# A change to a kernel

A Trainium2 kernel in Tile. Each change is traced through the code before it is run; then its result is given, and at the end why.

## The inputs

From the reference program:

~~~python
D_MODEL = 1024
BATCH = 1
SEQ = 256
DEPTH = 2
GRID_W = 64
BLOCK_Q = 128
EPS = 1e-6
N_BRANCH = 4
A_HEADS = 4
A_DH = 128
A_WIDTH = A_HEADS * A_DH
A_CHUNK = 128
A_CONV = 3
B_HEADS = 8
B_KV = 2
B_DH = 64
B_WIDTH = B_HEADS * B_DH
ROPE_THETA = 10000.0
C_HEADS = 8
C_DH = 64
C_WIDTH = C_HEADS * C_DH
C_WIN_R = 8
C_WIN_C = 16
D_HEADS = 4
D_DH = 64
D_DV = 2 * D_DH
D_WIDTH = D_HEADS * D_DV
D_FF = ((8 * D_MODEL + 3 * 256 - 1) // (3 * 256)) * 256
SPLIT_SIZES = (
    A_WIDTH, A_WIDTH, A_WIDTH, A_WIDTH, 4 * A_HEADS,
    B_WIDTH, B_KV * B_DH, B_KV * B_DH,
    C_WIDTH, C_WIDTH, C_WIDTH,
    2 * D_HEADS * D_DH, 2 * D_HEADS * D_DH, D_WIDTH,
    N_BRANCH * D_MODEL,
)
D_IN = sum(SPLIT_SIZES)
kernel_name = "hybrid_mlstm_gqa_natten_diffattn_encoder"
F32 = jnp.float32
_drawn_inputs = setup_inputs
def setup_inputs(seed: int = 0) -> dict:
    key = jax.random.key(seed)
    ks = jax.random.split(key, 26)
    L = DEPTH
    nrm = lambda k, shape, scale: jax.random.normal(k, shape, F32) * scale
    gain = lambda k, shape: 1.0 + 0.02 * jax.random.normal(k, shape, F32)
    fb = jnp.linspace(3.0, 6.0, A_HEADS, dtype=F32)
    zh = jnp.zeros((A_HEADS,), F32)
    gate_offset = jnp.concatenate([zh, fb, zh, fb])
    return {
        "x": jax.random.normal(ks[0], (BATCH, SEQ, D_MODEL), F32),
        "norm1_g": gain(ks[1], (L, D_MODEL)),
        "w_in": nrm(ks[2], (L, D_MODEL, D_IN), D_MODEL ** -0.5),
        "a_conv_w": nrm(ks[3], (L, A_CONV, 2 * A_WIDTH), A_CONV ** -0.5),
        "a_gate_bias": gate_offset[None] + nrm(ks[4], (L, 4 * A_HEADS), 0.1),
        "a_norm_g": gain(ks[5], (L, A_WIDTH)),
        "b_qnorm_g": gain(ks[6], (L, B_DH)),
        "b_knorm_g": gain(ks[7], (L, B_DH)),
        "c_rpb": nrm(ks[8], (L, C_HEADS, 2 * C_WIN_R - 1, 2 * C_WIN_C - 1), 0.02),
        "d_lambda_q1": nrm(ks[9], (L, D_DH), 0.1),
        "d_lambda_k1": nrm(ks[10], (L, D_DH), 0.1),
        "d_lambda_q2": nrm(ks[11], (L, D_DH), 0.1),
        "d_lambda_k2": nrm(ks[12], (L, D_DH), 0.1),
        "d_subln_g": gain(ks[13], (L, D_DV)),
        "w_up_a": nrm(ks[14], (L, A_WIDTH, D_MODEL), A_WIDTH ** -0.5),
        "w_up_b": nrm(ks[15], (L, B_WIDTH, D_MODEL), B_WIDTH ** -0.5),
        "w_up_c": nrm(ks[16], (L, C_WIDTH, D_MODEL), C_WIDTH ** -0.5),
        "w_up_d": nrm(ks[17], (L, D_WIDTH, D_MODEL), D_WIDTH ** -0.5),
        "w_out": nrm(ks[18], (L, D_MODEL, D_MODEL), D_MODEL ** -0.5),
        "norm2_g": gain(ks[19], (L, D_MODEL)),
        "w_ffn_gate": nrm(ks[20], (L, D_MODEL, D_FF), D_MODEL ** -0.5),
        "w_ffn_up": nrm(ks[21], (L, D_MODEL, D_FF), D_MODEL ** -0.5),
        "w_ffn_down": nrm(ks[22], (L, D_FF, D_MODEL), D_FF ** -0.5),
        "final_g": gain(ks[23], (D_MODEL,)),
    }
def setup_inputs(seed=0):
    import zlib
    import numpy as np
    out = dict(_drawn_inputs(seed))
    spreads = {}
    factors = {'a_norm_g': 6.042,
     'b_qnorm_g': 8.0,
     'b_knorm_g': 8.0,
     'c_rpb': 36.891,
     'd_lambda_q1': 4.439,
     'd_subln_g': 4.54,
     'norm2_g': 3.0,
     'final_g': 8.415}
    for name, (base, spread) in spreads.items():
        noise = np.random.default_rng([zlib.crc32(name.encode()), seed]).standard_normal(out[name].shape)
        drawn = base * np.exp(spread * noise) if base else spread * noise
        out[name] = jnp.asarray(drawn.astype(out[name].dtype))
    for name, factor in factors.items():
        out[name] = (out[name] * factor).astype(out[name].dtype)
    return out
~~~

## The kernel

This version passes the check below. Parts that the changes do not touch are left out, as marked.

~~~python
import math
from contextlib import ExitStack
import numpy as np
import concourse.bass as bass
import concourse.tile as tile
from concourse import mybir
from concourse.masks import make_identity
from concourse._compat import with_exitstack
F32 = mybir.dt.float32
F32R = mybir.dt.float32r
BF16 = mybir.dt.bfloat16
AF = mybir.ActivationFunctionType
ALU = mybir.AluOpType
AX = mybir.AxisListType
L = 2
S = 256
D = 1024
DFF = 2816
NFB = DFF // 256
EPS = 1e-6
NEG = -1e30
DEBUG = False
LIMIT = 3
O_AQ, O_AK, O_AV, O_AO, O_AG = 0, 512, 1024, 1536, 2048
O_BQ, O_BK, O_BV = 2064, 2576, 2704
O_CQ, O_CK, O_CV = 2832, 3344, 3856
O_DQ, O_DK, O_DV = 4368, 4880, 5392
O_GL = 5904
BRANCHES = ("a", "d", "b", "c")
GATE_SLOT = {"a": 0, "b": 1, "c": 2, "d": 3}
P_AGB, P_NG = 0, 16
P_QN, P_QS, P_KN, P_KS = 528, 592, 656, 720
P_L = 784
P_SUB = 1040
P_W = 1168
C_G1, C_G2, C_CONV = 0, 8, 16
C_W = 40
K_COS, K_SIN, K_TRI, K_CM = 0, 128, 256, 640
K_W = 704
def unit_order():
    o = []
    for n in ("aq", "ak", "av", "dq", "dk", "dv", "bq"):
        o += [("in", n, 0), ("in", n, 1)]
    o += [("bkv", 0, 0)]
    for n in ("cq", "ck", "cv", "ao"):
        o += [("in", n, 0), ("in", n, 1)]
    for b in BRANCHES:
        gates = [[("in", "g%s%d" % (b, c), 0), ("in", "g%s%d" % (b, c), 1)] for c in (0, 1)]
        ups = [[("up", b, c)] for c in (0, 1)]
        o += sum([gates[0], ups[0], gates[1], ups[1]] if b == BRANCHES[-1] else gates + ups, [])
    for kh in (0, 1):
        for c in (0, 1):
            o += [("wo", kh, c)]
    for j in range(NFB):
        o += [("gu", j, 0), ("gu", j, 1)]
        if 1 <= j < NFB - 1:
            o += [("dn", j - 1, 0)]
    o += [("dn", NFB - 2, 0), ("dn", NFB - 1, 0)]
    return o
NU = len(unit_order())
class Res:
    def __init__(self, tiles):
        self.free = list(tiles)
        self.pend = []
        self.n = len(tiles)
    def ok(self, n=1):
        return len(self.free) >= n
    def get(self):
        return self.free.pop(0)
    def put(self, *ts):
        self.pend += ts
    def flush(self):
        self.free += self.pend
        self.pend = []
@with_exitstack
def trunk(ctx: ExitStack, tc, x_in, wts, wag, par, parc, cst, dist, t2w, fg, out):
    nc = tc.nc
    V, A, G, T = nc.vector, nc.scalar, nc.gpsimd, nc.tensor
    order = unit_order()
    pool = ctx.enter_context(tc.tile_pool(name="sb", bufs=1))
    psp = ctx.enter_context(tc.tile_pool(name="ps", bufs=1, space=bass.MemoryType.PSUM))
    def sb(name, shape, dt=F32):
        return pool.tile(shape, dt, name=name, tag=name)
    dense = [psp.tile([128, 512], F32, name="pd%d" % i, tag="pd%d" % i) for i in range(3)]
    PS = Res([psp.tile([128, 512], F32, name="pa%d" % i, tag="pa%d" % i) for i in range(5)])
    W2 = Res([sb("w2_%d" % i, [128, 528]) for i in range(7)])
    K4 = Res([sb("k4_%d" % i, [128, 1024]) for i in range(6)])
    QK = Res([sb("qk_%d" % i, [128, 1024]) for i in range(4)])
    VV = Res([sb("vv_%d" % i, [128, 1032]) for i in range(3)])
    YT = Res([sb("yt_%d" % i, [128, 2, 4, S], F32R) for i in range(3)])
    T2 = Res([sb("t2_%d" % i, [128, 2, 384]) for i in range(2)])
    SM = Res([sb("sm_%d" % i, [128, 16]) for i in range(8)])
    everyres = [PS, W2, K4, QK, VV, YT, T2, SM]
    ident = sb("ident", [128, 128])
    make_identity(nc, ident)
    cs = sb("cs", [128, K_W])
    mA = sb("mA", [128, 384])
    alibi = sb("alibi", [128, 4, 384], BF16)
    mhalf = sb("mhalf", [128, 20])
    lnsc = sb("lnsc", [128, 1])
    x = sb("x", [128, 2, D])
    xT = sb("xT", [128, 2, 8, S], F32R)
    acc = sb("acc", [128, 2, D])
    pt = sb("pt", [128, P_W])
    pc2 = [sb("pc%d" % i, [128, C_W]) for i in range(L)]
    rope = sb("rope", [128, 4, 2, 64])
    rowz = sb("rowz", [128, 2, 2, 36])
    iz = sb("iz", [128, 2, 36])
    wagr = sb("wagr", [128, 128])
    wagh = sb("wagh", [128, 128], F32R)
    wagl = sb("wagl", [128, 128], F32R)
    NRAW, NHL = 3, 3
    raw = [sb("raw%d" % i, [128, 1024]) for i in range(NRAW)]
    whi = [sb("whi%d" % i, [128, 2048], F32R) for i in range(NHL)]
    wlo = [sb("wlo%d" % i, [128, 2048], F32R) for i in range(NHL)]
    with tc.manual_schedule():
        tasks = []
        pending = []
        state = {"load": 0, "split": 0.0, "bank": 0, "u": 0, "live": 0}
        total_units = L * NU
        def load_next():
            u = state["load"]
            if u < 2 * total_units:
                nc.sync.dma_start(raw[u % NRAW], wts[u // 2][:, (u % 2) * 1024:(u % 2 + 1) * 1024])
                state["load"] += 1
        def split_half():
            s = state["split"]
            u, h = int(s), int((s - int(s)) * 2)
            if u >= total_units or u >= state["live"] + NHL:
                return
            sl = slice(h * 1024, (h + 1) * 1024)
            r, hi, lo = raw[(2 * u + h) % NRAW], whi[u % NHL], wlo[u % NHL]
            A.activation(hi[:, sl], r, AF.Copy)
            V.tensor_tensor(lo[:, sl], r, hi[:, sl].bitcast(F32), op=ALU.subtract)
            state["split"] = s + 0.5
            load_next()
        def step_tasks(limit):
            n = 0
            for t in list(tasks):
                try:
                    idle = next(t)
                except StopIteration:
                    tasks.remove(t)
                    continue
                if not idle:
                    n += 1
                    if n >= limit:
                        break
            return n
        def flush():
            for r in everyres:
                r.flush()
        def slot(split=True, limit=LIMIT):
            flush()
            now = [p for p in pending if p[0] <= 0]
            rest = [(p[0] - 1, p[1]) for p in pending if p[0] > 0]
            pending[:] = rest
            for _, f in now:
                f()
            step_tasks(limit)
            if split:
                split_half()
        def later(f, d=1):
            pending.append((d, f))
        def until(cond):
            n = 0
            while not cond():
                slot(split=False, limit=8)
                n += 1
                assert n < 400, "stuck"
            if n and DEBUG:
                import traceback
                print("wait", n, "at unit", state["u"], order[(state["u"]) % NU], traceback.extract_stack()[-2].lineno)
        def bank():
            b = dense[state["bank"] % 3]
            state["bank"] += 1
            return b
        def unit(kind, a, b, keep=0):
            u = state["u"]
            state["live"] = u - keep
            assert order[u % NU] == (kind, a, b), (order[u % NU], kind, a, b)
            while state["split"] < u + 1:
                split_half()
            state["u"] = u + 1
            return whi[u % NHL], wlo[u % NHL]
        def mm3(ps, lh, ll, rh, rl, start, stop):
            T.matmul(ps, lh, rh, start=start, stop=False)
            T.matmul(ps, lh, rl, start=False, stop=False)
            T.matmul(ps, ll, rh, start=False, stop=stop)
        def tsl(t):
            return slice(t * 128, (t + 1) * 128)
        def x_ready(half):
            until(lambda: bnd["cnt"] >= 4 * bnd["i"] - 2 + 2 * half)
        def in512(name, evac):
            ps = (bank(), bank())
            for half in (0, 1):
                x_ready(half)
                hi, lo = unit("in", name, half)
                for t in (0, 1):
                    for k in range(4):
                        kt = half * 4 + k
                        w = slice(k * 512, (k + 1) * 512)
                        mm3(ps[t], xT[:, 0, kt, tsl(t)], xT[:, 1, kt, tsl(t)],
                            hi[:, w], lo[:, w], kt == 0, kt == 7)
                    if half == 1:
                        later(lambda t=t: evac(t, ps[t]))
                    slot()
        def split_psum(src, hi, lo):
            A.activation(hi, src, AF.Copy)
            V.tensor_tensor(lo, src, hi.bitcast(F32), op=ALU.subtract)
        def rsq(o, i, n):
            G.tensor_tensor(o, i, mhalf[:, :n], op=ALU.pow)
        xv = x_in.rearrange("(t p) d -> p t d", p=128)
        nc.scalar.dma_start(x[:, :, 0:512], xv[:, :, 0:512])
        load_next()
        nc.scalar.dma_start(pc2[0], parc[0])
        load_next()
        nc.scalar.dma_start(x[:, :, 512:1024], xv[:, :, 512:1024])
        for _ in range(NRAW - 2):
            load_next()
        nc.scalar.dma_start(pc2[1], parc[1])
        nc.gpsimd.dma_start(pt, par[0])
        nc.gpsimd.dma_start(wagr, wag[0])
        nc.gpsimd.dma_start(cs, cst)
        dtile = W2.get()
        nc.gpsimd.dma_start(dtile[:, :384], dist)
        V.memset(mhalf, -0.5)
        V.memset(lnsc, math.log(0.25 * 128 ** -0.5))
        G.memset(rowz, 0.0)
        G.memset(iz, 0.0)
        def tables():
            yield False
            yield False
            V.tensor_scalar(mA, cs[:, K_TRI:K_TRI + 384], -1.0, NEG, op0=ALU.add, op1=ALU.mult)
            yield False
            for h in range(4):
                V.tensor_scalar(alibi[:, h, :], dtile[:, :384], -(2.0 ** (-2.0 * (h + 1))), None, op0=ALU.mult)
            W2.put(dtile)
        stats = [sb("st%d" % i, [128, 12]) for i in range(2)]
        bnd = {"i": 0, "cnt": 0, "sq": 0}
        def boundary_chunk(t, c, gcol, st):
            while not (PS.ok(1) and W2.ok(1)):
                yield True
            p, w = PS.get(), W2.get()
            for k in range(4):
                T.transpose(p[:, k * 128:(k + 1) * 128], x[:, t, c * 512 + k * 128:c * 512 + (k + 1) * 128], ident)
            yield False
            w4 = w[:, :512].rearrange("p (k n) -> p k n", k=4)
            V.tensor_tensor(w4, p.rearrange("p (k n) -> p k n", k=4),
                            gcol[:, 4 * c:4 * c + 4].unsqueeze(2).to_broadcast([128, 4, 128]), op=ALU.mult)
            hi = xT[:, 0, 4 * c:4 * c + 4, tsl(t)]
            lo = xT[:, 1, 4 * c:4 * c + 4, tsl(t)]
            A.activation(hi, w4, AF.Copy)
            V.tensor_tensor(lo, w4, hi.bitcast(F32), op=ALU.subtract)
            PS.put(p)
            bnd["cnt"] += 1
            yield False
            A.activation(w[:, :512], x[:, t, c * 512:(c + 1) * 512], AF.Square,
                         accum_out=st[:, 2 * c + t:2 * c + t + 1])
            W2.put(w)
            bnd["sq"] += 1
            if bnd["sq"] % 4 == 0:
                stat_finish(st)
        def stat_finish(st):
            V.tensor_tensor(st[:, 4:6], st[:, 0:2], st[:, 2:4], op=ALU.add)
            V.tensor_scalar(st[:, 4:6], st[:, 4:6], 1.0 / D, EPS, op0=ALU.mult, op1=ALU.add)
            rsq(st[:, 6:8], st[:, 4:6], 2)
            V.tensor_scalar(st[:, 8:10], st[:, 6:8], 0.5, None, op0=ALU.mult)
            V.tensor_tensor(st[:, 10:12], st[:, 6:8], st[:, 8:10], op=ALU.mult)
        def next_stats():
            st = stats[bnd["i"] % 2]
            bnd["i"] += 1
            return st
        def transposer(src, dst, nt, evac):
            for j in range(0, nt, 2):
# ... lines 276 to 302 left out
        def conv_qk(tok, dst, base, pc):
            for hp in (0, 1):
                while not (PS.ok(1) and W2.ok(3)):
                    yield True
                p, xp, cv, th = PS.get(), W2.get(), W2.get(), W2.get()
# ... lines 308 to 316 left out
                for i in (0, 1):
                    w = C_CONV + 3 * (base + 2 * hp + i)
                    c = cv[:, i * 256:(i + 1) * 256]
                    V.tensor_scalar(c, p[:, i * 256:(i + 1) * 256], pc[:, w + 1:w + 2], None, op0=ALU.mult)
                    V.scalar_tensor_tensor(c, xv[:, i, 0:256], pc[:, w:w + 1], c, op0=ALU.mult, op1=ALU.add)
                    V.scalar_tensor_tensor(c, xv[:, i, 2:258], pc[:, w + 2:w + 3], c, op0=ALU.mult, op1=ALU.add)
# ... lines 323 to 328 left out
                yield False
        def a_gates(st, gps, res):
            while not W2.ok(3):
                yield True
# ... lines 333 to 344 left out
            for t in (0, 1):
                V.scalar_tensor_tensor(g[:, 16 * t:16 * t + 16], p[:, 16 * t:16 * t + 16], st[:, 6 + t:7 + t],
                                       pt[:, P_AGB:P_AGB + 16], op0=ALU.mult, op1=ALU.add)
            PS.put(p)
# ... lines 349 to 354 left out
            mn, ab = w1[:, 48:64], w1[:, 64:80]
            V.tensor_scalar(mn, f, 0.0, None, op0=ALU.min)
            A.activation(ab, f, AF.Abs)
            A.activation(ab, ab, AF.Exp, scale=-1.0)
            yield False
            z, q, pl = w1[:, 80:96], w1[:, 96:112], w1[:, 112:128]
            V.tensor_scalar(z, ab, 2.0, None, op0=ALU.add)
            V.reciprocal(z, z)
            V.tensor_tensor(z, z, ab, op=ALU.mult)
            V.tensor_tensor(q, z, z, op=ALU.mult)
            V.tensor_scalar(pl, q, 1.0 / 17.0, None, op0=ALU.mult)
            for n in (15, 13, 11, 9, 7, 5, 3):
                V.scalar_tensor_tensor(pl, pl, 1.0 / n, q, op0=ALU.add, op1=ALU.mult)
# ... lines 368 to 390 left out
            PS.put(p)
            V.tensor_scalar(w2[0:36, 128:384], ar, 0.0, None, op0=ALU.max)
            a_, b_ = w2, w0
            for i in range(8):
# ... lines 395 to 417 left out
            W2.put(w1)
        def a_main(l, st, B):
            q, k, g = B["q"], B["k"], B["g"]
            while not K4.ok(1):
# ... lines 422 to 509 left out
        def soft_item(B, i, kind, vcols):
# ... lines 511 to 521 left out
            for c in (0, 1):
# ... lines 523 to 527 left out
                else:
                    for qt in (0, 1):
                        off = (1 - qt) * 128
                        bias = B["t2"][i][:, c, off:off + 256] if kind == "c" else alibi[:, i, off:off + 256]
                        V.tensor_tensor_reduce(e[c][:, qt * 256:(qt + 1) * 256], ps[c][:, qt * 256:(qt + 1) * 256],
                                               bias, 1.0, -3e38, ALU.add, ALU.max,
                                               accum_out=mx[:, 2 * c + qt:2 * c + qt + 1])
                    V.tensor_scalar(nm[:, c2], mx[:, c2], -1.0, None, op0=ALU.mult)
                for qt in (0, 1):
                    n = 2 * c + qt
                    q2 = slice(qt * 256, (qt + 1) * 256)
                    A.activation(e[c][:, q2], (ps[c] if kind == "b" else e[c])[:, q2], AF.Exp,
                                 scale=sc[:, qt:qt + 1] if kind == "b" else 1.0,
                                 bias=nm[:, n:n + 1], accum_out=zz[:, n:n + 1])
                PS.put(ps[c])
                if kind != "d":
                    V.reciprocal(rz[:, c2], zz[:, c2])
# ... lines 545 to 547 left out
            if kind == "d":
                V.reciprocal(rz, zz)
                V.tensor_scalar(rz[:, 2:4], rz[:, 2:4], B["nlam"], None, op0=ALU.mult)
                for qt in (0, 1):
                    q2 = slice(qt * 256, (qt + 1) * 256)
                    V.tensor_scalar(e[0][:, q2], e[0][:, q2], rz[:, qt:qt + 1], None, op0=ALU.mult)
                    V.scalar_tensor_tensor(e[0][:, q2], e[1][:, q2], rz[:, 2 + qt:3 + qt], e[0][:, q2],
                                           op0=ALU.mult, op1=ALU.add)
                yield False
            nc_ = 1 if kind == "d" else 2
            while not PS.ok(nc_):
                yield True
            ps = [PS.get() for _ in range(nc_)]
            for c in range(nc_):
                for kt in (0, 1):
                    for qt in (0, 1):
                        T.transpose(ps[c][:, kt * 256 + qt * 128:kt * 256 + (qt + 1) * 128],
                                    e[c][:, qt * 256 + kt * 128:qt * 256 + (kt + 1) * 128], ident)
            yield False
            for c in range(nc_):
                if c == 0:
                    A.activation(e[c][:, 0:512], ps[c], AF.Copy)
                else:
                    V.tensor_copy(e[c][:, 0:512], ps[c])
            PS.put(*ps)
            yield False
            while not PS.ok(1):
# ... lines 575 to 583 left out
            for qt in (0, 1):
# ... lines 585 to 589 left out
                else:
                    A.activation(y[:, 0:64], p[:, qt * 128:qt * 128 + 64], AF.Identity, scale=rz[:, qt:qt + 1])
                    V.tensor_scalar(y[:, 64:128], p[:, 320 + qt * 128:384 + qt * 128], rz[:, 2 + qt:3 + qt], None,
                                    op0=ALU.mult)
            PS.put(p)
            W2.put(*e)
            SM.put(sm)
            B["done"] += 1
        def spawn_items(B, kind, vcols, gate=None):
            for i in range(4):
                if gate is not None:
                    yield from gate(i)
                tasks.append(soft_item(B, i, kind, vcols))
        def new_y(B):
            while not K4.ok(1):
                yield True
            B["yraw"] = K4.get()
            B["y"] = B["yraw"].rearrange("p (t n) -> p t n", t=2)
            B["done"] = 0
        def finish(B):
            yield from y_up(B["y"], lambda yt: B.__setitem__("yt", yt))
            K4.put(B["yraw"])
# ... lines 612 to 619 left out
                def ev(o, i, nm=nm):
                    if nm == "q":
                        A.activation(o, i, AF.Copy, scale=scale)
                    else:
                        V.tensor_copy(o, i)
# ... lines 625 to 627 left out
        def d_main(l, B):
            li = 0.8 - 0.6 * math.exp(-0.3 * l)
            while not SM.ok(2):
                yield True
# ... lines 632 to 641 left out
            V.tensor_tensor(sm[:, 2:3], sm[:, 1:2], sm[:, 0:1], op=ALU.subtract)
            V.tensor_scalar(sm[:, 2:3], sm[:, 2:3], -li, None, op0=ALU.add)
            B["nlam"] = sm[:, 2:3]
            B["ss"] = ss
# ... lines 646 to 669 left out
        def b_main(l, B, bsm):
# ... lines 671 to 690 left out
            for t in (0, 1):
                for (src, nh, ci, si) in ((q3[:, t], 8, 0, 1), (k3[:, t, 0:2], 2, 2, 3)):
# ... lines 693 to 702 left out
                    yield False
            V.tensor_scalar(b20, b20, 0.125, None, op0=ALU.mult)
            W2.put(wa, wb)
            B["sc"] = bsm
# ... lines 707 to 725 left out
            yield from qk_to_T(B, 0.125)
            yield from new_y(B)
            while "v" not in B:
                yield True
            def gate(i):
                while not T2.ok(1):
                    yield True
                t2 = T2.get()
                nc.sync.dma_start(t2, t2w[l, i])
                tv = t2.rearrange("p h (s n) -> p (h s) n", n=64)
                G.tensor_tensor(tv, tv, cs[:, K_CM:K_CM + 64].unsqueeze(1).to_broadcast([128, 12, 64]), op=ALU.add)
                B["t2"][i] = t2
                yield False
            v3 = B["v"][:, 0:1024].rearrange("p (t n) -> p t n", t=2)
            yield from spawn_items(B, "c", lambda kt, i: v3[:, kt, i * 128:(i + 1) * 128], gate)
            while B["done"] < 4:
                yield True
            QK.put(B["q"], B["k"])
            VV.put(B["v"])
            yield from finish(B)
        bsm = sb("bsm", [128, 2, 10])
        mvt = sb("mvt", [128, 16])
        st = next_stats()
        for t in (0, 1):
            tasks.append(boundary_chunk(t, 0, pc2[0][:, C_G1:C_G1 + 8], st))
        until(lambda: bnd["cnt"] == 2)
        for _ in range(2):
            split_half()
        for t in (0, 1):
            tasks.append(boundary_chunk(t, 1, pc2[0][:, C_G1:C_G1 + 8], st))
        tasks.append(tables())
        for l in range(L):
            Bs = {b: {} for b in BRANCHES}
            pc = pc2[l]
            rc = lambda t, st=st: st[:, 6 + t:7 + t]
            rh = lambda t, st=st: st[:, 8 + t:9 + t]
            def tok_evac(B, key, res, st=st):
                until(lambda: res.ok(1))
                tl = res.get()
                left = [2]
                def ev(t, p):
                    A.activation(tl[:, t * 512:(t + 1) * 512], p, AF.Identity, scale=rc(t))
                    left[0] -= 1
                    if left[0] == 0:
                        B[key] = tl
                return ev
            Ba = Bs["a"]
            Ba["mvt"] = mvt
            A.activation(wagh, wagr, AF.Copy)
            V.tensor_tensor(wagl, wagr, wagh.bitcast(F32), op=ALU.subtract)
            in512("aq", tok_evac(Ba, "qt", K4))
            until(lambda: PS.ok(1))
            gps = PS.get()
            for kt in range(8):
                w = slice(16 * kt, 16 * kt + 16)
                mm3(gps[0:16, 0:256], wagh[:, w], wagl[:, w], xT[:, 0, kt, :], xT[:, 1, kt, :], kt == 0, kt == 7)
            Ba["g"] = {}
            def a_flow(l=l, st=st, Ba=Ba, gps=gps):
                for nm, base in (("q", 0), ("k", 4)):
                    while (nm + "t") not in Ba:
# ... lines 786 to 792 left out
                while "v" not in Ba or "m" not in Ba["g"]:
                    yield True
                yield from a_main(l, st, Ba)
            tasks.append(a_gates(st, gps, Ba["g"]))
            tasks.append(a_flow())
            slot()
            in512("ak", tok_evac(Ba, "kt", K4))
            until(lambda: VV.ok(1))
            va = VV.get()
            va4 = va.rearrange("p (t h n) -> p t h n", t=2, h=4)
            G.memset(va.rearrange("p (g n) -> p g n", n=129)[:, :, 128:129], 1.0)
            cnt = [0]
            def ev_av(t, p):
                A.activation(va4[:, t, :, 0:128], p.rearrange("p (h n) -> p h n", h=4), AF.Identity, scale=rc(t))
                cnt[0] += 1
                if cnt[0] == 2:
                    Ba["v"] = va
            in512("av", ev_av)
            tasks.append(d_main(l, Bs["d"]))
            in512("dq", tok_evac(Bs["d"], "qt", K4))
            in512("dk", tok_evac(Bs["d"], "kt", K4))
            in512("dv", tok_evac(Bs["d"], "v", VV))
            Bb = Bs["b"]
            in512("bq", tok_evac(Bb, "qt", K4))
            tasks.append(b_main(l, Bb, bsm))
            until(lambda: VV.ok(1))
            vb = VV.get()
            hi, lo = unit("bkv", 0, 0)
            left = [2]
            def ev_bkv(t, p):
                A.activation(vb[:, t * 256:(t + 1) * 256], p[:, 0:256], AF.Identity, scale=rc(t))
                left[0] -= 1
                if left[0] == 0:
                    Bb["v"] = vb
            for t in (0, 1):
                p = bank()
                for kt in range(8):
                    w = slice(kt * 256, (kt + 1) * 256)
                    mm3(p[:, 0:256], xT[:, 0, kt, tsl(t)], xT[:, 1, kt, tsl(t)], hi[:, w], lo[:, w], kt == 0, kt == 7)
                later(lambda t=t, p=p: ev_bkv(t, p))
                slot()
            tasks.append(c_main(l, Bs["c"]))
            in512("cq", tok_evac(Bs["c"], "qt", K4))
            in512("ck", tok_evac(Bs["c"], "kt", K4))
            in512("cv", tok_evac(Bs["c"], "v", VV))
            until(lambda: K4.ok(1))
            go = K4.get()
            gl_ = [2]
            def ev_ao(t, p):
                o = go[:, t * 512:(t + 1) * 512]
                A.activation(o, p, AF.Tanh, scale=rh(t))
                V.scalar_tensor_tensor(o, o, 1.0, pt[:, P_NG:P_NG + 512], op0=ALU.add, op1=ALU.mult)
                gl_[0] -= 1
                if gl_[0] == 0:
                    Ba["go"] = go
            in512("ao", ev_ao)
            mTs = {}
            def mt_chunk(c):
                while not YT.ok(1):
                    yield True
                m = YT.get()
                for t in (0, 1):
                    while not PS.ok(1):
                        yield True
                    p = PS.get()
                    for k in range(4):
                        T.transpose(p[:, k * 128:(k + 1) * 128],
                                    acc[:, t, c * 512 + k * 128:c * 512 + (k + 1) * 128], ident)
                    yield False
                    p4 = p.rearrange("p (k n) -> p k n", k=4)
                    hi_, lo_ = m[:, 0, :, tsl(t)], m[:, 1, :, tsl(t)]
                    A.activation(hi_, p4, AF.Copy, scale=0.5)
                    V.scalar_tensor_tensor(lo_, p4, 0.5, hi_.bitcast(F32), op0=ALU.mult, op1=ALU.subtract)
                    PS.put(p)
                mTs[c] = m
            for bi, b in enumerate(BRANCHES):
                ths = {}
                def gates_(c, ths=ths, b=b):
                    until(lambda: K4.ok(1))
                    th = ths[c] = K4.get()
                    def ev_g(t, p):
                        A.activation(th[:, t * 512:(t + 1) * 512], p, AF.Tanh, scale=rh(t))
                    in512("g%s%d" % (b, c), ev_g)
                def ups_(c, ths=ths, b=b, bi=bi):
                    until(lambda: "yt" in Bs[b])
                    yt = Bs[b]["yt"]
                    th = ths[c]
                    hi, lo = unit("up", b, c)
                    def ev_u(t, p):
                        g = th[:, t * 512:(t + 1) * 512]
                        a = acc[:, t, c * 512:(c + 1) * 512]
                        if bi == 0:
                            V.scalar_tensor_tensor(a, g, 1.0, p, op0=ALU.add, op1=ALU.mult)
                        else:
                            V.scalar_tensor_tensor(g, g, 1.0, p, op0=ALU.add, op1=ALU.mult)
                            (G if bi < 3 else V).tensor_tensor(a, a, g, op=ALU.add)
                        if t == 1:
                            K4.put(th)
                            if bi == 3:
                                tasks.append(mt_chunk(c))
                    for t in (0, 1):
                        p = bank()
                        for k in range(4):
                            w = slice(k * 512, (k + 1) * 512)
                            mm3(p, yt[:, 0, k, tsl(t)], yt[:, 1, k, tsl(t)], hi[:, w], lo[:, w], k == 0, k == 3)
                        later(lambda t=t, p=p: ev_u(t, p))
                        slot()
                    if c == 1:
                        YT.put(yt)
                if bi == 3:
                    gates_(0), ups_(0), gates_(1), ups_(1)
                else:
                    gates_(0), gates_(1), ups_(0), ups_(1)
            st2 = next_stats()
            until(lambda: 0 in mTs and PS.ok(4))
            oacc = {(t, c): PS.get() for c in (0, 1) for t in (0, 1)}
            def resid(t, c, p, gcol, st_):
                V.tensor_tensor(x[:, t, c * 512:(c + 1) * 512], x[:, t, c * 512:(c + 1) * 512], p, op=ALU.add)
                PS.put(p)
                later(lambda: tasks.insert(0, boundary_chunk(t, c, gcol, st_) if gcol is not None
                                           else final_chunk(t, c, st_)), 0)
            for kh in (0, 1):
                until(lambda: kh in mTs)
                m = mTs[kh]
                for c in (0, 1):
                    hi, lo = unit("wo", kh, c)
                    for t in (0, 1):
                        for k in range(4):
                            w = slice(k * 512, (k + 1) * 512)
                            mm3(oacc[t, c], m[:, 0, k, tsl(t)], m[:, 1, k, tsl(t)], hi[:, w], lo[:, w],
                                kh == 0 and k == 0, kh == 1 and k == 3)
                        if kh == 1:
                            later(lambda t=t, c=c: resid(t, c, oacc[t, c], pc[:, C_G2:C_G2 + 8], st2), 0)
                        slot()
                YT.put(m)
            hTs = {}
            dacc = {}
            def ffn_chunk(j, ps):
                while not (W2.ok(2) and YT.ok(1)):
                    yield True
                th, h, hT = W2.get(), W2.get(), YT.get()
                for t in (0, 1):
                    a_ = th[:, t * 256:(t + 1) * 256]
                    b_ = h[:, t * 256:(t + 1) * 256]
                    A.activation(a_, ps[t][:, 0:256], AF.Tanh, scale=st2[:, 8 + t:9 + t])
                    V.scalar_tensor_tensor(a_, a_, 1.0, ps[t][:, 0:256], op0=ALU.add, op1=ALU.mult)
                    V.scalar_tensor_tensor(b_, ps[t][:, 256:512], st2[:, 10 + t:11 + t], a_, op0=ALU.mult, op1=ALU.mult)
                    yield False
                while not PS.ok(1):
                    yield True
                p = PS.get()
                for t in (0, 1):
                    for k in (0, 1):
                        T.transpose(p[:, k * 256 + t * 128:k * 256 + (t + 1) * 128],
                                    h[:, t * 256 + k * 128:t * 256 + (k + 1) * 128], ident)
                yield False
                split_psum(p.rearrange("p (k n) -> p k n", k=2), hT[:, 0, 0:2, :], hT[:, 1, 0:2, :])
                PS.put(p)
                W2.put(th, h)
                hTs[j] = hT
            def ffn_gu(j):
                ps = (bank(), bank())
                for half in (0, 1):
                    x_ready(half)
                    hi, lo = unit("gu", j, half)
                    for t in (0, 1):
                        for k in range(4):
                            kt = half * 4 + k
                            w = slice(k * 512, (k + 1) * 512)
                            mm3(ps[t], xT[:, 0, kt, tsl(t)], xT[:, 1, kt, tsl(t)], hi[:, w], lo[:, w],
                                kt == 0, kt == 7)
                        if half == 1 and t == 0:
                            later(lambda: tasks.insert(0, ffn_chunk(j, ps)))
                        slot()
            def dn_mm(j, t, cc, hi, lo):
                hr = hTs[j]
                for k in (0, 1):
                    hh, hl = hr[:, 0, k, tsl(t)], hr[:, 1, k, tsl(t)]
                    first, last = j == 0 and k == 0, j == NFB - 1 and k == 1
                    for c in cc:
                        w = slice(k * 1024 + c * 512, k * 1024 + (c + 1) * 512)
                        mm3(dacc[t, c], hh, hl, hi[:, w], lo[:, w], first, last)
            def ffn_dn(j):
                until(lambda: j in hTs)
                if not dacc:
                    until(lambda: PS.ok(4))
                    for c in (0, 1):
                        for t in (0, 1):
                            dacc[t, c] = PS.get()
                hi, lo = unit("dn", j, 0)
                for t in (0, 1):
                    dn_mm(j, t, (0, 1), hi, lo)
                    slot()
                YT.put(hTs[j])
            for j in range(NFB):
                ffn_gu(j)
                if 1 <= j < NFB - 1:
                    ffn_dn(j - 1)
            last = l == L - 1
            st = next_stats()
            if not last:
                nc.scalar.dma_start(pt, par[l + 1])
                nc.scalar.dma_start(wagr, wag[l + 1])
                gcol = pc2[l + 1][:, C_G1:C_G1 + 8]
            else:
                until(lambda: K4.ok(1))
                fgt = K4.get()
                nc.scalar.dma_start(fgt, fg.to_broadcast([128, D]))
                gcol = None
            def final_chunk(t, c, st_):
                xs = x[:, t, c * 512:(c + 1) * 512]
                while not W2.ok(1):
                    yield True
                w = W2.get()
                A.activation(w[:, :512], xs, AF.Square, accum_out=st_[:, 2 * c + t:2 * c + t + 1])
                W2.put(w)
                V.tensor_tensor(xs, xs, fgt[:, c * 512:(c + 1) * 512], op=ALU.mult)
                if c == 1:
                    V.tensor_tensor(st_[:, 4 + t:5 + t], st_[:, t:t + 1], st_[:, 2 + t:3 + t], op=ALU.add)
                    V.tensor_scalar(st_[:, 4 + t:5 + t], st_[:, 4 + t:5 + t], 1.0 / D, EPS, op0=ALU.mult, op1=ALU.add)
                    rsq(st_[:, 6 + t:7 + t], st_[:, 4 + t:5 + t], 1)
                    V.tensor_scalar(xs, xs, st_[:, 6 + t:7 + t], None, op0=ALU.mult)
                    nc.sync.dma_start(out[t * 128:(t + 1) * 128, 512:1024], xs)
                    x0 = x[:, t, 0:512]
                    A.activation(x0, x0, AF.Identity, scale=st_[:, 6 + t:7 + t])
                    nc.scalar.dma_start(out[t * 128:(t + 1) * 128, 0:512], x0)
                yield False
            j0, j1 = NFB - 2, NFB - 1
            until(lambda: j0 in hTs)
            w0 = unit("dn", j0, 0)
            w1 = unit("dn", j1, 0, 1)
            for c in (0, 1):
                for t in (0, 1):
                    dn_mm(j0, t, (c,), *w0)
                    until(lambda: j1 in hTs)
                    dn_mm(j1, t, (c,), *w1)
                    later(lambda t=t, c=c: resid(t, c, dacc[t, c], gcol, st), 0)
                    slot()
            YT.put(hTs[j0], hTs[j1])
            if last:
                until(lambda: not tasks and not pending)
def _layout(inp):
    f = {k: np.asarray(v) for k, v in inp.items()}
    dperm = np.concatenate([np.arange(0, 16), np.arange(32, 48), np.arange(16, 32), np.arange(48, 64)])
    swap = np.concatenate([dperm[32:], dperm[:32]])
    bh = (0, 4, 1, 5, 2, 6, 3, 7)
    bq = np.concatenate([O_BQ + 64 * h + dperm for h in bh])
    bk = np.concatenate([O_BK + 64 * h + dperm for h in range(2)])
    ydperm = np.concatenate([64 * h + np.arange(64) for h in bh])
    dcols = np.concatenate([np.concatenate([c * 256 + h * 64 + np.arange(64) for c in (0, 1)]) for h in range(4)])
    r512 = np.arange(512)
    cols = {"aq": O_AQ + r512, "ak": O_AK + r512, "av": O_AV + r512, "ao": O_AO + r512,
            "bq": bq, "cq": O_CQ + r512, "ck": O_CK + r512, "cv": O_CV + r512,
            "dq": O_DQ + dcols, "dk": O_DK + dcols, "dv": O_DV + r512}
    for b in BRANCHES:
        for c in (0, 1):
            cols["g%s%d" % (b, c)] = O_GL + GATE_SLOT[b] * D + c * 512 + r512
    bkv = np.concatenate([bk, O_BV + np.arange(128)])
    wts = np.empty((L * NU, 128, 2048), np.float32)
    u = 0
    for l in range(L):
        w_in = f["w_in"][l]
        ups = {b: f["w_up_" + b][l] for b in BRANCHES}
        ups["b"] = ups["b"][ydperm]
        for kind, a, b in unit_order():
            if kind == "in":
                m = w_in[b * 512:(b + 1) * 512][:, cols[a]].reshape(4, 128, 512)
            elif kind == "bkv":
                m = w_in[:, bkv].reshape(8, 128, 256)
            elif kind == "up":
                m = ups[a][:, b * 512:(b + 1) * 512].reshape(4, 128, 512)
            elif kind == "wo":
                m = f["w_out"][l][a * 512:(a + 1) * 512, b * 512:(b + 1) * 512].reshape(4, 128, 512)
            elif kind == "gu":
                r, c = slice(b * 512, (b + 1) * 512), slice(a * 256, (a + 1) * 256)
                m = np.concatenate([f["w_ffn_gate"][l][r, c], f["w_ffn_up"][l][r, c]], axis=1).reshape(4, 128, 512)
            else:
                m = f["w_ffn_down"][l][a * 256:(a + 1) * 256].reshape(2, 128, 1024)
            wts[u] = m.transpose(1, 0, 2).reshape(128, 2048)
            u += 1
    wag = np.stack([f["w_in"][l][:, O_AG:O_AG + 16].reshape(8, 128, 16).transpose(1, 0, 2).reshape(128, 128)
                    for l in range(L)])
    par = np.empty((L, 128, P_W), np.float32)
    parc = np.empty((L, 128, C_W), np.float32)
    for l in range(L):
        row = np.concatenate([
            f["a_gate_bias"][l], f["a_norm_g"][l],
            f["b_qnorm_g"][l][dperm], f["b_qnorm_g"][l][swap], f["b_knorm_g"][l][dperm], f["b_knorm_g"][l][swap],
            f["d_lambda_q1"][l], f["d_lambda_k1"][l], f["d_lambda_q2"][l], f["d_lambda_k2"][l],
            f["d_subln_g"][l]])
        par[l] = row
        parc[l, :, C_G1:C_G2] = f["norm1_g"][l].reshape(8, 128).T
        parc[l, :, C_G2:C_CONV] = f["norm2_g"][l].reshape(8, 128).T
        parc[l, :, C_CONV:] = f["a_conv_w"][l].reshape(3, 8, 128).transpose(2, 1, 0).reshape(128, 24)
    p = np.arange(128)
    ri = np.arange(6)[None, :] - 2 - (p // 64)[:, None] + 7
    ci = np.clip(np.arange(64)[None, :] - (p % 64)[:, None] + 15, 0, 30)
    t2w = f["c_rpb"][:, :, ri[:, :, None], ci[:, None, :]]
    t2w = t2w.reshape(L, 4, 2, 128, 384).transpose(0, 1, 3, 2, 4)
    return {"x": f["x"].reshape(S, D), "wts": wts, "wag": wag, "par": par, "parc": parc, "t2w": t2w,
            "fg": f["final_g"].reshape(1, D), **_consts()}
def _consts():
    p = np.arange(128)
    t = np.arange(S)
    inv = (np.float32(10000.0) ** (-np.arange(16, dtype=np.float32) / np.float32(16))).astype(np.float32)
    ang = np.concatenate([(t // 64).astype(np.float32)[:, None] * inv, (t % 64).astype(np.float32)[:, None] * inv], 1)
    c, s = np.cos(ang).astype(np.float32), np.sin(ang).astype(np.float32)
    cst = np.zeros((128, K_W), np.float32)
    cst[:, K_COS:K_COS + 128] = np.concatenate([c, c], 1).reshape(2, 128, 64).transpose(1, 0, 2).reshape(128, 128)
    cst[:, K_SIN:K_SIN + 128] = np.concatenate([-s, s], 1).reshape(2, 128, 64).transpose(1, 0, 2).reshape(128, 128)
    cst[:, K_TRI:K_TRI + 128] = p[:, None] <= p[None, :]
    cst[:, K_TRI + 128:K_TRI + 256] = 1.0
    cst[:, K_TRI + 256:K_TRI + 384] = p[:, None] >= p[None, :]
    col = p % 64
    w0 = np.clip(col - 8, 0, 48)
    kc = np.arange(64)
    cst[:, K_CM:K_CM + 64] = np.where((kc[None] >= w0[:, None]) & (kc[None] < w0[:, None] + 16), 0.0, NEG)
    dist = np.abs(p[:, None] + 128 - np.arange(384)[None, :]).astype(np.float32)
    return {"cst": cst, "dist": dist}
_INS = ["x", "wts", "wag", "par", "parc", "cst", "dist", "t2w", "fg"]
def kernel(**inputs):
# ... lines 1114 to 1116 left out
    data = _layout(inputs)
    nc = _bacc.Bacc("TRN2", target_bir_lowering=False, num_devices=1)
    arrays, args = {}, []
    for name in _INS:
        a = np.ascontiguousarray(data[name])
        arrays["in_%s_dram" % name] = a
        args.append(nc.dram_tensor("in_%s_dram" % name, a.shape, mybir.dt.from_np(a.dtype), kind="ExternalInput").ap())
    args.append(nc.dram_tensor("out_0_dram", (S, D), F32, kind="ExternalOutput").ap())
    with _tile.TileContext(nc) as tc:
        trunk(tc, *args)
    r = _run(nc, [arrays], core_ids=[0])
    return r.results[0]["out_0_dram"].reshape(1, S, D)
~~~

## The check

Each version is built for the chip and then run in the instruction-level simulator with its race detector on. The run must end, and the outputs must be finite and agree with the reference within bounds. A version can fail by a data race, a semaphore race, a deadlock, NaN or inf, wrong values, a read of memory that it has not written, or a refusal by the build. The simulator fills memory that was never written with NaN and refuses most reads of bytes that still belong to an earlier tile. Tile gives a tile its slot at its first write; tiles of one tag take their slots in the order in which the code first writes them, while other ready work may be reordered; a deadlock over slots is found when the kernel is built.

## Change 1, to the kernel above

~~~diff
--- before.py
+++ after.py
@@ -20,7 +20,7 @@
 EPS = 1e-6
 NEG = -1e30
 DEBUG = False
-LIMIT = 3
+LIMIT, SLOT, FILL, SPLIT_FIRST = 3, 2.6, 1.6, True
 O_AQ, O_AK, O_AV, O_AO, O_AG = 0, 512, 1024, 1536, 2048
 O_BQ, O_BK, O_BV = 2064, 2576, 2704
 O_CQ, O_CK, O_CV = 2832, 3344, 3856
@@ -72,10 +72,26 @@
     def flush(self):
         self.free += self.pend
         self.pend = []
+class Meter:
+    def __init__(self, eng, fixed, per):
+        self.eng, self.fixed, self.per, self.used, self.lag = eng, fixed, per, 0.0, 0.0
+    def __getattr__(self, name):
+        f = getattr(self.eng, name)
+        def call(out, *a, **k):
+            self.used += self.fixed + self.per * math.prod(out.shape[1:])
+            return f(out, *a, **k)
+        return call
+    def turn(self, span):
+        self.lag = max(0.0, self.lag + self.used - span)
+        self.used = 0.0
+    @property
+    def load(self):
+        return self.lag + self.used
 @with_exitstack
 def trunk(ctx: ExitStack, tc, x_in, wts, wag, par, parc, cst, dist, t2w, fg, out):
     nc = tc.nc
-    V, A, G, T = nc.vector, nc.scalar, nc.gpsimd, nc.tensor
+    G, T = nc.gpsimd, nc.tensor
+    V, A = Meter(nc.vector, 0.08, 1.05e-3), Meter(nc.scalar, 0.2, 0.85e-3)
     order = unit_order()
     pool = ctx.enter_context(tc.tile_pool(name="sb", bufs=1))
     psp = ctx.enter_context(tc.tile_pool(name="ps", bufs=1, space=bass.MemoryType.PSUM))
@@ -114,7 +130,7 @@
     whi = [sb("whi%d" % i, [128, 2048], F32R) for i in range(NHL)]
     wlo = [sb("wlo%d" % i, [128, 2048], F32R) for i in range(NHL)]
     with tc.manual_schedule():
-        tasks = []
+        tasks, urgent = [], []
         pending = []
         state = {"load": 0, "split": 0.0, "bank": 0, "u": 0, "live": 0}
         total_units = L * NU
@@ -134,9 +150,16 @@
             V.tensor_tensor(lo[:, sl], r, hi[:, sl].bitcast(F32), op=ALU.subtract)
             state["split"] = s + 0.5
             load_next()
-        def step_tasks(limit):
+        def step_tasks(limit, span):
             n = 0
+            for t in list(urgent):
+                try:
+                    next(t)
+                except StopIteration:
+                    urgent.remove(t)
             for t in list(tasks):
+                if span and max(V.load, A.load) > span * FILL:
+                    break
                 try:
                     idle = next(t)
                 except StopIteration:
@@ -150,22 +173,26 @@
         def flush():
             for r in everyres:
                 r.flush()
-        def slot(split=True, limit=LIMIT):
+        def slot(split=True, limit=LIMIT, span=SLOT):
             flush()
+            V.turn(span)
+            A.turn(span)
             now = [p for p in pending if p[0] <= 0]
             rest = [(p[0] - 1, p[1]) for p in pending if p[0] > 0]
             pending[:] = rest
             for _, f in now:
                 f()
-            step_tasks(limit)
-            if split:
+            if split and SPLIT_FIRST:
+                split_half()
+            step_tasks(limit, span)
+            if split and not SPLIT_FIRST:
                 split_half()
         def later(f, d=1):
             pending.append((d, f))
         def until(cond):
             n = 0
             while not cond():
-                slot(split=False, limit=8)
+                slot(split=False, limit=8, span=0)
                 n += 1
                 assert n < 400, "stuck"
             if n and DEBUG:
@@ -747,12 +774,12 @@
         mvt = sb("mvt", [128, 16])
         st = next_stats()
         for t in (0, 1):
-            tasks.append(boundary_chunk(t, 0, pc2[0][:, C_G1:C_G1 + 8], st))
+            urgent.append(boundary_chunk(t, 0, pc2[0][:, C_G1:C_G1 + 8], st))
         until(lambda: bnd["cnt"] == 2)
         for _ in range(2):
             split_half()
         for t in (0, 1):
-            tasks.append(boundary_chunk(t, 1, pc2[0][:, C_G1:C_G1 + 8], st))
+            urgent.append(boundary_chunk(t, 1, pc2[0][:, C_G1:C_G1 + 8], st))
         tasks.append(tables())
         for l in range(L):
             Bs = {b: {} for b in BRANCHES}
@@ -889,7 +916,7 @@
                         if t == 1:
                             K4.put(th)
                             if bi == 3:
-                                tasks.append(mt_chunk(c))
+                                urgent.append(mt_chunk(c))
                     for t in (0, 1):
                         p = bank()
                         for k in range(4):
@@ -909,7 +936,7 @@
             def resid(t, c, p, gcol, st_):
                 V.tensor_tensor(x[:, t, c * 512:(c + 1) * 512], x[:, t, c * 512:(c + 1) * 512], p, op=ALU.add)
                 PS.put(p)
-                later(lambda: tasks.insert(0, boundary_chunk(t, c, gcol, st_) if gcol is not None
+                later(lambda: urgent.append(boundary_chunk(t, c, gcol, st_) if gcol is not None
                                            else final_chunk(t, c, st_)), 0)
             for kh in (0, 1):
                 until(lambda: kh in mTs)
@@ -962,7 +989,7 @@
                             mm3(ps[t], xT[:, 0, kt, tsl(t)], xT[:, 1, kt, tsl(t)], hi[:, w], lo[:, w],
                                 kt == 0, kt == 7)
                         if half == 1 and t == 0:
-                            later(lambda: tasks.insert(0, ffn_chunk(j, ps)))
+                            later(lambda: urgent.append(ffn_chunk(j, ps)))
                         slot()
             def dn_mm(j, t, cc, hi, lo):
                 hr = hTs[j]
@@ -1030,7 +1057,7 @@
                     slot()
             YT.put(hTs[j0], hTs[j1])
             if last:
-                until(lambda: not tasks and not pending)
+                until(lambda: not tasks and not urgent and not pending)
 def _layout(inp):
     f = {k: np.asarray(v) for k, v in inp.items()}
     dperm = np.concatenate([np.arange(0, 16), np.arange(32, 48), np.arange(16, 32), np.arange(48, 64)])
~~~

### Trace

1. Hunks in order.
   - Constants: `SLOT`, `FILL` and `SPLIT_FIRST` join `LIMIT`.
   - `Meter` wraps an engine, adds an estimated cost per call, forwards the call.
   - `V` and `A` become `Meter`s; `G` and `T` stay raw.
   - A second list, `urgent`, appears.
   - `step_tasks(limit, span)` steps every urgent generator, then normal ones until load exceeds `span * FILL` or the limit is met.
   - `slot` calls `turn`, and runs `split_half` before the tasks (whi, wlo, raw).
   - `until` passes `span=0`.
   - `boundary_chunk`, `mt_chunk`, `final_chunk`, `ffn_chunk` move to `urgent`; `insert(0, …)` becomes `append`.
   - The final `until` also waits for `urgent`.
   No shape, bank count, pool tag or operand changes; emission order does.

2. Is `Meter` a legal stand-in? `__getattr__` fires only for absent attributes; `eng`, `fixed`, `per`, `used`, `lag` are set in `__init__`, and `load` is a property. `call(out, *a, **k)` forwards `out` first. Every printed call, such as `V.memset(mhalf, -0.5)` and `A.activation(hi[:, sl], r, AF.Copy)`, gives the output first; `out=` as a keyword would also bind. `out.shape[1:]` is taken from a tile or view, and `math` is imported. DMAs use `nc.scalar` directly. The engine instruction emitted is identical to before.

3. Can a split overwrite weights still needed? `split_half` now precedes tasks, but its guard is `u >= state["live"] + NHL`. With live = u0 and NHL = 3, units through u0+2 may be split; u0+3, which shares buffer u0 % 3, is refused. For the last pair, `unit("dn", j1, 0, 1)` sets live to j0's unit, so both remain. Raw half n uses slot n % 3 and `load_next` is issued after the reads of that slot. The guard closes it wherever the call sits.

4. Can starvation let a dense bank be reused unread? `in512` evacuations go through `pending`, which `slot` runs unconditionally before tasks. First trip: banks 0,1; t=0's evacuation runs in the half-1, t=1 slot. The next `in512` takes banks 2,0, writes 2, and its slot evacuates bank 1; bank 0 was evacuated a slot earlier. The load test does not touch this path.

5. `ffn_chunk` reads dense banks from a task, so it is the delicate one. For j=0 `later` has d=1: queued before the (half 1, t 0) slot, appended in the (half 1, t 1) slot, and stepped there, reading `ps[0]`. The following slot reads `ps[1]`. For j=1 banks 2,0 are taken: bank 2 is written, then a slot reads bank 1, then bank 0 is written, already read. This holds only if its first step does not idle on `W2.ok(2) and YT.ok(1)`.
   By then every branch's `yt` exists, and boundary chunks hold at most a few of seven W2. YT: the m tiles are put after each `kh`. Afterwards hT0 and hT1 are held, and hT0 is put after `ffn_dn(0)`, four slots before chunk 2 asks. A middle trip j=5 holds hT4 and wants hT5: two of three. At j=10, hT9 and hT10: two. No idle follows from the printed lines. Since urgent work bypasses the load break, starvation cannot delay it.

6. Do statistics precede their readers? `x_ready` counts `cnt`, not `sq`. Start: `until(cnt == 2)` ends with two chunks one step short. aq slot 1 finishes them and starts the c=1 pair; slot 2 brings cnt to 4; slot 3 (half 1, t 0) brings sq to 4 and calls `stat_finish`. The first evacuation with `rc(t)` is run in slot 4. One slot of margin, in the right order.
   After wo: resids run in slots s1 to s4, each chunk is appended and first stepped a slot later. The last chunk, (t=1, c=1), is appended in s5, has cnt in s6 and sq in s7. gu(0) uses s5, s6, s7, and its `ffn_chunk` first runs in s8, after `stat_finish` in s7. The next layer's aq repeats this count: its first evacuation is s8. PS suffices: s1's put is flushed in s2, making two free.

7. Does append in place of `insert(0)` confuse which half is ready? `x_ready(0)` assumes the first two counted chunks are c=0. Urgent is stepped oldest first and c=0 resids come first, so older chunks take PS and W2 before newer ones. In `final_chunk`, c=1 reads `st_[:, t:t+1]` written by c=0 of that t; the c=0 pair is appended two slots earlier and does its writing in its first successful step. Ordered.

8. xT, pt and stats reuse: boundary chunks overwrite xT only after `resid`, which follows emission of all gates or all `gu` units. `pt` is reloaded after the FFN loop, by which time all four `yt` were demanded by `ups_`, so the branch tasks have read it. `stats` alternates two tiles and next layer's `st` returns to the first after its users finish. Tile adds the semaphores for these dependencies from emission order.

9. Could the load test stop progress? In `until`, `turn(0)` only accumulates lag, so later slots may skip normal tasks for a while as 2.6 drains per slot. But with `span=0` the test `span and …` is false, so `until` steps up to eight. Every main-loop need of K4, VV, PS, `yt` or `mTs` goes through `until`, hence starvation ends there.
   Does delay create hold-and-wait on K4? A heavy moment: d's y, bq, cq, ck, go, th0 is six of six. d can finish with its own QK and return y; a_flow stands earlier in the list and takes the freed tile, then releases go and y, freeing QK for b and c. For YT, at most two of `yt_c`, m0 and m1 are held at once, with no further claimant. Parts of a_main, b_main, conv_qk, soft_item and y_up are left out, so their full holds cannot be counted.

10. `tables` now can be skipped in a loaded slot. It stands first in `tasks`, so whenever any normal task steps, it steps before a_main reads `mA` or soft items read `alibi`. Four steps finish it, well before `in512("dq")` is done. `mt_chunk` reads acc after `ev_u` with t == 1 has emitted both adds, because it is appended there. The closing `until` covers `urgent`, so the output DMAs of `final_chunk` are issued.

11. Weighing: no wrong order was found. The riskiest new access is `ffn_chunk`'s read of `ps[0]` and `ps[1]`, closed by the unconditional `for t in list(urgent)` loop. The remaining doubt is a "stuck" assertion from task interleaving in omitted lines, ahead of any value fault. The forecast is that it passes.

Verdict before the run: it passes the check (chance of passing: 86 in 100).

### Result

The version passed the check.

## Why change 1 passed

A near version read memory that it had not written, or went out of bounds:

~~~text
RuntimeError: Attempt to read data for sbuf tensor st0_150 (id: 66) accessed memory that's uninitialized
~~~

From that version to this one (the hunks that bear on the fault; 4 others are left out):

~~~diff
--- before.py
+++ after.py
@@ -21,5 +21,5 @@
 NEG = -1e30
 DEBUG = False
-LIMIT, SLOT, FILL, SPLIT_FIRST = 5, 2.6, 1.2, True
+LIMIT, SLOT, FILL, SPLIT_FIRST = 3, 2.6, 1.6, True
 O_AQ, O_AK, O_AV, O_AO, O_AG = 0, 512, 1024, 1536, 2048
 O_BQ, O_BK, O_BV = 2064, 2576, 2704
@@ -131,5 +131,5 @@
     wlo = [sb("wlo%d" % i, [128, 2048], F32R) for i in range(NHL)]
     with tc.manual_schedule():
-        tasks = []
+        tasks, urgent = [], []
         pending = []
         state = {"load": 0, "split": 0.0, "bank": 0, "u": 0, "live": 0}
@@ -153,4 +153,9 @@
         def step_tasks(limit, span):
             n = 0
+            for t in list(urgent):
+                try:
+                    next(t)
+                except StopIteration:
+                    urgent.remove(t)
             for t in list(tasks):
                 if span and max(V.load, A.load) > span * FILL:
@@ -770,10 +775,10 @@
         st = next_stats()
         for t in (0, 1):
-            tasks.append(boundary_chunk(t, 0, pc2[0][:, C_G1:C_G1 + 8], st))
+            urgent.append(boundary_chunk(t, 0, pc2[0][:, C_G1:C_G1 + 8], st))
         until(lambda: bnd["cnt"] == 2)
         for _ in range(2):
             split_half()
         for t in (0, 1):
-            tasks.append(boundary_chunk(t, 1, pc2[0][:, C_G1:C_G1 + 8], st))
+            urgent.append(boundary_chunk(t, 1, pc2[0][:, C_G1:C_G1 + 8], st))
         tasks.append(tables())
         for l in range(L):
~~~

The closest place is the first read of `st` in layer 0. `x_ready` waits on `bnd["cnt"]`, raised before `accum_out=st[...]` and `stat_finish(st)`; nothing waits on `sq`. The `aq` evacuation with `scale=rc(t)` comes from `pending` in slot 4 regardless.

Here `for t in list(urgent)` steps the chunks without a load test: cnt reaches 4 in slot 2, `stat_finish` runs in slot 3.

The near version kept the chunks in `tasks`, under `break` at 2.6 × 1.2 = 3.12. Recounted by hand with the printed `Meter` costs, V's load in slot 1 is about 3.73, so all four chunks are skipped. Slot 2 steps them; `until` then lifts cnt to 4 and carries its load. Slot 3 has about 3.31 and breaks before the c=1 squares, so slot 4 evacuates with `st` unwritten. The message names `st0`, the first `next_stats()` tile; the reader is likely `tok_evac`'s activation. The rule is the code's: emission order must put the write first, and the simulator refuses a read of unwritten bytes such as this one. `FILL` 1.6 puts the threshold at 4.16, but only `urgent` makes the order independent of load; the raised threshold alone was not run.

On a chip. No chip run of this version is shown, and a pass in the simulator leaves that open.

The trace in hindsight. Step 6 decided it: the aq slots, `stat_finish` in slot 3 against the evacuation in slot 4, recount correctly, and step 5 notes that urgent work "bypasses the load break". Step 11 ranked `ffn_chunk` riskiest, though the near run failed on step 6's tile.

Step 4 is false in "The next `in512` takes banks 2,0, writes 2, and its slot evacuates bank 1": on this first trip the bare `slot()` after `tasks.append(a_flow())` evacuates bank 1 before `ak` begins. Step 5's bank numbers are false too: 56 calls of `bank()` precede `ffn_gu` in a layer, so j=0 takes banks 2,0 and j=1 takes banks 1,2; the order of reads and writes that it argues is unchanged.

Step 9's K4 and list-order account rests on left-out lines, and step 10's "well before `in512("dq")` is done" was not counted. The pass settles the doubt over a "stuck" assertion for this build.

To carry over. When a scheduler change lets generator steps be skipped by load, check each consumer issued unconditionally: its guard must cover the producer's last write, here `sq` and not only `cnt`, or the producer must be exempt from skipping.
